# A change to a kernel

A Trainium2 kernel in Tile for eight cores. Each change is traced through the code before it is run; then its result is given, and at the end why.

## The inputs

From the reference program:

~~~python
D_MODEL = 1024
BATCH = 1
SEQ = 512
DEPTH = 1
HEAD_DIM = 64
NSA_HEADS = D_MODEL // 2 // HEAD_DIM
NSA_KV_GROUPS = 2
CMP_BLOCK = 32
CMP_STRIDE = 16
CMP_HIDDEN = 256
SEL_BLOCK = 64
SEL_TOPN = 16
NSA_WINDOW = 512
SWA_HEADS = D_MODEL // 2 // HEAD_DIM
SWA_KV_HEADS = 2
SWA_WINDOW = 128
REL_BUCKETS = 32
REL_MAX_DIST = 128
MEM_LEN = 256
XATTN_HEADS = 4
XATTN_HEAD_DIM = D_MODEL // XATTN_HEADS
D_FF = ((8 * D_MODEL // 3 + 127) // 128) * 128
NSA_WIDTH = NSA_HEADS * HEAD_DIM
NSA_KV_WIDTH = NSA_KV_GROUPS * HEAD_DIM
SWA_WIDTH = SWA_HEADS * HEAD_DIM
SWA_KV_WIDTH = SWA_KV_HEADS * HEAD_DIM
IN_WIDTH = NSA_WIDTH + 6 * NSA_KV_WIDTH + 3 * NSA_HEADS + SWA_WIDTH + 2 * SWA_KV_WIDTH + 2 * D_MODEL
Q_BLOCK = 128
EPS = 1e-6
NEG_INF = -1e30
FORCE = 1e4
kernel_name = 'hybrid_nsa_swa_sink_macaron_layer'
~~~

The reference program's inputs, by name, type and shape, before any split over the cores:

~~~text
x: bfloat16 [1, 512, 1024]
mem: bfloat16 [1, 256, 1024]
norm_ffn1: bfloat16 [1, 1024]
w1_gate: bfloat16 [1, 1024, 2816]
w1_up: bfloat16 [1, 1024, 2816]
w1_down: bfloat16 [1, 2816, 1024]
norm_mix: bfloat16 [1, 1024]
w_in: bfloat16 [1, 1024, 4120]
cmp_pe_k: bfloat16 [1, 32, 64]
cmp_w1_k: bfloat16 [1, 2048, 256]
cmp_w2_k: bfloat16 [1, 256, 64]
cmp_pe_v: bfloat16 [1, 32, 64]
cmp_w1_v: bfloat16 [1, 2048, 256]
cmp_w2_v: bfloat16 [1, 256, 64]
attn_sinks: bfloat16 [1, 8]
rel_bias: bfloat16 [32, 16]
w_up_a: bfloat16 [1, 512, 1024]
w_up_b: bfloat16 [1, 512, 1024]
w_out: bfloat16 [1, 1024, 1024]
norm_xattn: bfloat16 [1, 1024]
norm_mem: bfloat16 [1, 1024]
w_xq: bfloat16 [1, 1024, 1024]
w_xkv: bfloat16 [1, 1024, 2048]
w_xo: bfloat16 [1, 1024, 1024]
norm_ffn2: bfloat16 [1, 1024]
w2_gate: bfloat16 [1, 1024, 2816]
w2_up: bfloat16 [1, 1024, 2816]
w2_down: bfloat16 [1, 2816, 1024]
norm_final: bfloat16 [1024]
~~~

## The kernel

This version passes the check below. Parts that the changes do not touch are left out, as marked.

~~~python
import math
from contextlib import ExitStack
import numpy as np
import ml_dtypes
import concourse.bass as bass
from concourse import mybir
BF = mybir.dt.bfloat16
F32 = mybir.dt.float32
H = mybir.dt.float16
ACT = mybir.ActivationFunctionType
ALU = mybir.AluOpType
AX = mybir.AxisListType
GROUPS = [list(range(8))]
ALL = ("core_a", "core_b", "hbm")
D = 1024
EPS = 1e-6
NEG = -1e30
TABW = 1024
FS = 64.0
def input_shard_spec():
    return {
        "w1_gate": (None, None, ALL),
# ... lines 23 to 32 left out
def _bucket(d):
    d = np.maximum(d, 0)
    dm = np.maximum(d, 1).astype(np.float32)
    large = 16 + (np.log(dm / np.float32(16)) / np.float32(math.log(8.0)) * 16).astype(np.int32)
    large = np.minimum(large, 31)
    return np.where(d < 16, d, large)
# ... lines 39 to 54 left out
        for half in range(2):
# ... lines 56 to 58 left out
    for half in range(2):
# ... lines 60 to 62 left out
def kernel(tc, ins, outs):
    nc = tc.nc
    V, A, PE, G, SP = nc.vector, nc.scalar, nc.tensor, nc.gpsimd, nc.sync
# ... lines 66 to 69 left out
    W = {k: v[0] for k, v in ins.items() if len(v.shape) == 3}
    pid = nc.sync.partition_id()
    pidg = nc.gpsimd.partition_id()
    with ExitStack() as es:
# ... lines 74 to 76 left out
        dr = es.enter_context(tc.tile_pool(name="dr", bufs=1, space=bass.MemoryType.DRAM))
        pp = es.enter_context(tc.psum_pool(name="pp", bufs=6))
        pt = es.enter_context(tc.psum_pool(name="pt", bufs=2))
        def S(name, shape, dt=BF, tag=None, bufs=1):
            return sb.tile(shape, dt, name=name, tag=tag or name, bufs=bufs)
        def PS(shape, dt=F32):
            return pp.tile(shape, dt, name="ps", tag="ps")
        def PT(shape, dt=BF):
            return pt.tile(shape, dt, name="pst", tag="pst")
        def preload(f):
            A.preload_act_table(f)
        def fmaj(k):
            return W[k].rearrange("(k p) n -> p k n", p=128)
# ... lines 90 to 94 left out
        A.dma_start(out=rows1[:], in_=ins["norm_ffn1"][0].rearrange("(k p) -> k p", p=128))
        A.dma_start(out=cst[:, 0:128], in_=cst_d[:, 0:128])
        ident, idrev, rep, sel = cst[:, 0:128], cst[:, 128:256], cst[0:64, 256:512], cst[:, 512:536]
        def ffn_w(i, tag):
            t = S(f"wf{i}", [128, 8704], tag=tag)
            return (t[:, 0:2816].rearrange("p (k n) -> p k n", k=8), t[:, 2816:5632].rearrange("p (k n) -> p k n", k=8),
                    t[:, 5632:8704].rearrange("p (k n) -> p k n", k=3))
        def gu_load(i, wg, wu, h, n=4):
            for wt, k in ((wg, f"w{i}_gate"), (wu, f"w{i}_up")):
                SP.dma_start(out=wt[:, n * h:n * h + n, :], in_=fmaj(k)[:, n * h:n * h + n, :])
        def down_load(i, wd):
            SP.dma_start(out=wd[:, 0:2, :], in_=W[f"w{i}_down"][0:256, :].rearrange("(k p) n -> p k n", p=128))
            SP.dma_start(out=wd[0:96, 2, :], in_=W[f"w{i}_down"][256:352, :])
# ... lines 108 to 150 left out
        def wgs_load(j):
            SP.dma_start(out=wGs[:, :, j, :],
                         in_=W["w_in"][:, 2072 + D * j:2072 + D * j + D].rearrange("(k p) (c n) -> c p k n", p=128, c=8)[bass.ds(pid, 1)].squeeze(0))
        SP.dma_start(out=wAB[:, 0:4, 0:512], in_=win[:, 0:4, 0:512])
        fence_d = dr.tile([1, 256], BF, name="fence_d")
        fence_h = dr.tile([1, 256], H, name="fence_h")
        nf = [0]
        def fence(ap):
            SP.dma_start(out=(fence_d if ap.dtype == BF else fence_h)[0:1, 8 * nf[0]:8 * nf[0] + 8], in_=ap)
            nf[0] += 1
# ... lines 161 to 169 left out
        idh = S("idh", [128, 128], H)
# ... lines 171 to 177 left out
        def warm(n):
            ps = PT([128, 512], F32)
            for _ in range(n):
                PE.matmul(ps[:, 0:384], ident, cst[:, 0:384], start=True, stop=True)
# ... lines 182 to 184 left out
        for _ in range(8):
            PE.matmul(psz[:], wz[:, 0:128], wz[:], start=True, stop=True)
        def gcol(n):
            return gF[:, {3: 0, 1: 8, 2: 16, 4: 24, 5: 32}[n]:][:, 0:8]
        def sumsq(tiles, ss, t0):
            for t, xx in enumerate(tiles):
                junk = S(f"jk{nf[0]}{t0}{t}", [128, D], tag=f"jk{t % 2}")
                if t % 2 == 0:
                    A.activation(junk[:], xx, ACT.Square, accum_out=ss[:, t0 + t:t0 + t + 1])
                else:
                    V.scalar_tensor_tensor(junk[:], xx, 1.0, xx, ALU.mult, ALU.mult, accum_out=ss[:, t0 + t:t0 + t + 1])
        def rdiag(ss, n, nt):
            rt = S(f"rt{n}", [128, nt], F32)
            A.activation(rt[:], ss[:], ACT.Sqrt, bias=epst[:], scale=1.0 / D)
            rr = S(f"rr{n}", [128, nt], F32)
            V.reciprocal(rr[:], rt[:])
            dg = [wk.tile([128, 128], H, name=f"dg{t}", tag=f"dg{t}", bufs=1) for t in range(nt)]
            for t in range(nt):
                V.tensor_scalar(dg[t][:], ident, rr[:, t:t + 1], None, ALU.mult)
            return dg
# ... lines 205 to 210 left out
        NV = 5
        def xpose(a):
            for t in range(2):
                pv, pa = PS([128, NV, 128], BF), (PT if a else PS)([128, 8 - NV, 128], BF)
                for ft in range(8):
                    PE.transpose((pv[:, ft, :] if ft < NV else pa[:, ft - NV, :]), xa[a][:, t, 128 * ft:128 * ft + 128], ident)
                hv = hT[a].rearrange("p k (r t q) -> p t k q r", r=4, t=2)[:, t]
                for lo, hi in ([(0, 2), (2, NV)] if a == 0 and t == 1 else [(0, NV)]):
                    V.tensor_tensor(hv[:, lo:hi], pv[:, lo:hi].rearrange("p k (q r) -> p k q r", r=4),
                                    g1F[:, lo:hi].unsqueeze(2).unsqueeze(3).to_broadcast([128, hi - lo, 32, 4]), ALU.mult)
                for ft in range(NV, 8):
                    A.activation(hv[:, ft], pa[:, ft - NV, :].rearrange("p (q r) -> p q r", r=4), ACT.Copy, scale=g1F[:, ft:ft + 1])
        sizes = [128, 128, 96]
        act = [None, None]
        def gate_up(wg, wu, mov, ms, hooks=()):
            pg = {m: PS([128, 2, 256]) for m in ms}
            for k in range(8):
                if k >= 2 and k - 2 < len(hooks):
                    hooks[k - 2]()
                for m in ms:
                    for j, wt in enumerate((wg, wu)):
                        PE.matmul(pg[m][:sizes[m], j, :], wt[:, k, 128 * m:128 * m + sizes[m]], mov(k),
                                  start=(k == 0 and j == 0), stop=(k == 7), skip_group_check=True)
            return pg
        def silu(a, pg, ms, rb=None):
            zts, sgs = {}, {}
            for m in ms:
                z = sizes[m]
                sgs[m] = wk.tile([128, 256], H, name="sg", tag="sg", bufs=3)
                gate = pg[m][:z, 0, :]
                if rb is not None:
                    zts[m] = wk.tile([128, 2, 256], H, name="zt", tag="zt", bufs=3)
# ... lines 243 to 250 left out
        def down_mm(a, wd, fts):
            pss = [PS([128, 2, 256]) for _ in range(len(fts) // 2)]
            for ks in ((0, 1), (2,)):
                for n, ft in enumerate(fts):
                    for kk in ks:
                        PE.matmul(pss[n // 2][:, n % 2, :], wd[:sizes[kk], kk, 128 * ft:128 * ft + 128], act[a][:sizes[kk], kk, :],
                                  start=(kk == 0 and n % 2 == 0), stop=(kk == 2), skip_group_check=True)
            return pss
        def down_out(part, pss, nft=4):
            for n, ps in enumerate(pss):
                w = min(2, nft - 2 * n)
                dst = part[:, :, 2 * n:2 * n + w, :].rearrange("p s f i -> p f s i")
                src = ps[:, 0:w].rearrange("p f (s i) -> p f s i", s=8)
                if n % 2 == 0:
                    A.copy(dst, src)
                else:
                    V.tensor_copy(dst, src)
        def down_all(wd, split):
            tiles = [[PS([128, 2, 256]) for _ in range((n + 1) // 2)] for n in split]
            where = [(p, n) for p in range(2) for n in range(split[p])]
            for ks in ((0, 1), (2,)):
                for ft, (p, n) in enumerate(where):
                    for kk in ks:
                        PE.matmul(tiles[p][n // 2][:, n % 2, :], wd[:sizes[kk], kk, 128 * ft:128 * ft + 128], act[1][:sizes[kk], kk, :],
                                  start=(kk == 0 and n % 2 == 0), stop=(kk == 2), skip_group_check=True)
            return tiles
        def a2a(cc, recv, part, n):
            return cc.remote_dma_broadcast_einops(recv, part[:].rearrange("p s f i -> p s (f i)"),
                                                  remote_sem=cc.sems[n], rearrange="R p S f -> S p R f")
        def new_act(i):
            for a in range(2):
                act[a] = S(f"act{i}{a}", [128, 3, 256], H, tag=f"act{a}")
            last = i == 2 and [S("part2_10", [128, 8, 5, 32], H, tag="hT"), S("part2_11", [128, 8, 3, 32], H, tag="part11")]
            return [[S(f"part{i}_{a}{p}", [128, 8, 4, 32], H, tag=f"part{a}{p}") for p in range(2)] if i == 1 or a == 0 else last
                    for a in range(2)]
        def rsum(recv, first=None, res=None, cutf=4):
            out = []
            spans = [(0, cutf), (cutf, 8)]
            for lo, hi in spans:
                ps = PS([128, hi - lo, 32])
                if first is not None:
                    for ft in range(lo, hi):
                        PE.matmul(ps[:, ft - lo, :], first[:, 128 * ft:128 * ft + 128], ident[0:32, 0:32],
                                  start=(ft == lo), stop=False, skip_group_check=True)
                else:
                    PE.matmul(ps[:], idh[:], res[:, lo:hi, :], start=True, stop=False, skip_group_check=True)
                out.append(ps)
            for p in range(2):
                for q in range(8):
                    PE.matmul(out[p][:].rearrange("p f i -> p (f i)"), id32[:], recv[p][:, q, :],
                              start=False, stop=(q == 7), skip_group_check=True)
            return out
        tab = S("tab", [8, 2, TABW], tag="wxo")
        tabd = dr.tile([8, 2, TABW], BF, name="tabd")
        NK = [256, 512]
# ... lines 306 to 309 left out
        def mid_consts():
            gps = PT([128, 44])
            PE.transpose(gps[:], rows[:], ident[0:44, 0:44])
            V.tensor_copy(gT[:], gps[:])
            G.tensor_copy(gF[:, 0:8], gT[:, 0:8])
            G.tensor_scalar(gF[:, 8:16], gT[:, 8:16], 1.0 / 16, None, ALU.mult)
            G.tensor_scalar(gF[:, 16:24], gT[:, 16:24], 1.0 / 32, None, ALU.mult)
            G.tensor_scalar(gF[:, 24:32], gT[:, 24:32], 1.0 / 16, None, ALU.mult)
            G.tensor_scalar(gF[:, 32:40], gT[:, 32:40], 1.0 / 64, None, ALU.mult)
            G.tensor_copy(kcS[:, :, :, 62], gT[:, 40:44].rearrange("p (j m) -> p j m", j=2))
            G.memset(kcS[:, :, :, 63], 0.0)
        def mid_tab(w, hh):
            ps = PT([8, 512], F32)
            PE.matmul(ps[:], relp[:, 8 * w:8 * w + 8],
                      onehot[:, w * TABW + 512 * hh:w * TABW + 512 * hh + 512], start=True, stop=True)
            A.copy(tab[:, w, 512 * hh:512 * hh + 512], ps[:])
        G.tensor_copy(sinkf[:], sink_bf[:])
        G.tensor_copy(relp[:].rearrange("p (w h g) -> p w h g", w=2, h=4), relaug[:].rearrange("p (w g h) -> p w h g", w=2, g=2))
        G.tensor_scalar(nsink[:], sinkf[:], -1.0, None, ALU.mult)
        G.tensor_copy(idh[:], ident)
        G.tensor_scalar(id32[:], ident, FS, None, ALU.mult)
        xpose(0)
# ... lines 332 to 334 left out
        def stats(a):
            sumsq([xa[a][:, t, :] for t in range(2)], ss0, 2 * a)
        def stats0():
            stats(1)
            dgs.extend(rdiag(ss0, 0, 4))
            preload(ACT.Silu)
        def spread0():
            psr = PT([128, 4, 128], F32)
            for t in range(4):
                PE.matmul(psr[:, t, :], onesh[:], dgs[t][:], start=True, stop=True, skip_group_check=True)
            for a in range(2):
                V.tensor_copy(rrb[:, a, :].rearrange("p (r t q) -> p t q r", r=4, t=2),
                              psr[:, 2 * a:2 * a + 2, :].rearrange("p t (q r) -> p t q r", r=4))
        dgs = []
        mov1 = [lambda k, a=a: hT[a][:, k, :] for a in range(2)]
        stats(0)
        pg0 = gate_up(w1g, w1u, mov1[0], (0, 1, 2), [lambda: None, lambda: (xpose(1), stats0())] + [lambda: None] * 3 + [spread0])
        silu(0, pg0, (0, 1, 2), rrb[:, 0, :].rearrange("p (r i) -> p r i", r=8))
        pg1 = gate_up(w1g, w1u, mov1[1], (0,))
# ... lines 354 to 365 left out
        if True:
            es_c = ExitStack()
            cc = es_c.enter_context(tc.collective(replica_groups=GROUPS, shared_outs=[rv[0][0][:], rv[0][1][:], rv[1][0][:], rv[1][1][:], ka[:], va[0][:], va[1][:], big[:]], sems=12))
            inc = [None] * 12
            AI = {(0, 0): 0, (1, 0): 1, (0, 1): 10, (1, 1): 11}
            def down(a, wd, part, p):
                pss = down_mm(a, wd, [4 * p + f for f in range(4)])
                down_out(part[a][p], pss)
                n = AI[a, p]
                inc[n] = a2a(cc, rv[a][p][:], part[a][p], n)
            def get(a):
                for p in range(2):
                    cc.wait_inc(cc.sems[AI[a, p]], inc[AI[a, p]], acquire=[rv[a][p][:]])
            skip = lambda: None
            pg1 = gate_up(w1g, w1u, mov1[1], (1,), [mid_consts, skip, lambda: mid_tab(0, 0), skip, lambda: mid_tab(0, 1)])
            silu(1, pg1, (1,), rrb[:, 1, :].rearrange("p (r i) -> p r i", r=8))
            SP.dma_start(out=wAB[:, 4:8, 0:512], in_=win[:, 4:8, 0:512])
            down(0, w1d, part, 0)
            down(0, w1d, part, 1)
            fence(part[0][0][0:1, 7, 3, 0:8])
            for j in range(2):
                SP.dma_start(out=wkv[:, :, j, :],
                             in_=W["w_xkv"].rearrange("(k p) (j c n) -> c p k j n", p=128, j=2, c=8)[bass.ds(pid, 1), :, :, j, :].squeeze(0))
            sumsq(memt, ss3, 0)
            pg1 = gate_up(w1g, w1u, mov1[1], (2,), [lambda: mid_tab(1, 0), skip, skip, lambda: mid_tab(1, 1)])
            silu(1, pg1, (2,), rrb[:, 1, :].rearrange("p (r i) -> p r i", r=8))
            get(0)
# ... lines 393 to 396 left out
            def kvraw(a):
                ps = rsum(rv[a], xo_own[:, a, :])
                sq = wk.tile([128, 8, 32], BF, name="sq", tag="sq", bufs=1)
                for p in range(2):
                    sl = slice(4 * p, 4 * p + 4)
                    V.tensor_tensor(hr[a][p][:], ps[p][:], gcol(1)[:, sl].unsqueeze(2).to_broadcast([128, 4, 32]), ALU.mult)
                    A.activation(sq[:, sl, :], ps[p][:], ACT.Square)
                return ps, sq
            kowns = []
            def kproj(a, sq, nxt=None):
                psk = PS([128, 5, 32])
                for k0 in (0, 4):
                    for j, (wt, c0) in enumerate(cols):
                        for k in range(k0, k0 + 4):
                            PE.matmul(psk[:, j, :], wt[:, k, c0:c0 + 128], hr[a][k // 4][:, k % 4, :], start=(k == 0 and j == 0), stop=(k == 7),
                                      skip_group_check=True)
                    if k0 == 0:
                        psn = PT([128, 32], F32)
                        for k in range(8):
                            PE.matmul(psn[:], ones[:], sq[:, k, :], start=(k == 0), stop=(k == 7))
                rt = wk.tile([128, 32], F32, name="frt", tag="frt")
# ... lines 418 to 420 left out
                rr = wk.tile([128, 32], F32, name="frr", tag="frr")
                V.reciprocal(rr[:], rt[:])
                kown = wk.tile([128, 160], H, name="kown", tag="kown")
                V.tensor_tensor(kown[:].rearrange("p (j i) -> p j i", j=5), psk[:], rr[:].unsqueeze(1).to_broadcast([128, 5, 32]), ALU.mult)
                kowns.append(kown)
                inc[2 + 2 * a] = cc.remote_dma_broadcast_einops(ka[:, a], kown[:], remote_sem=cc.sems[2 + 2 * a], repeat="R p f -> S p R f")
                for p in range(2):
                    V.tensor_tensor(h2[:, a, 4 * p:4 * p + 4, :], hr[a][p][:], rr[:].unsqueeze(1).to_broadcast([128, 4, 32]), ALU.mult)
            def vproj(a):
                psv = PS([96, 128])
                for k in range(8):
                    for j, (wt, c0) in enumerate([(wAB, 896), (wAB, 1152), (wC, 664)]):
                        PE.matmul(psv[32 * j:32 * j + 32, :], h2[:, a, k, :], wt[:, k, c0:c0 + 128], start=(k == 0), stop=(k == 7),
                                  skip_group_check=True)
                vown = wk.tile([96, 128], H, name="vown", tag="vown")
                A.copy(vown[:], psv[:])
                inc[3 + 2 * a] = cc.remote_dma_broadcast_einops(va[a][:].rearrange("p t b c -> p (t b) c"), vown[:],
                                                                remote_sem=cc.sems[3 + 2 * a],
                                                                repeat="R (x i) c -> S (i R) x c", sizes={"i": 16, "x": 6})
            def keep(a, ps):
                for p in range(2):
                    A.activation(x1h[:, 4 * p:4 * p + 4, 32 * a:32 * a + 32], ps[p][:], ACT.Copy, scale=2.0)
# ... lines 443 to 445 left out
            for p in range(2):
                down_out(part[1][p], pd[p])
                inc[AI[1, p]] = a2a(cc, rv[1][p][:], part[1][p], AI[1, p])
            fence(part[1][1][0:1, 7, 3, 0:8])
            tap = tabd[:]
            for hd in range(4):
# ... lines 452 to 455 left out
            cw2 = S("cw2", [128, 2, 2, 64])
            for j, k in enumerate("kv"):
                SP.dma_start(out=cw1[:, j], in_=W[f"cmp_w1_{k}"].rearrange("(m p) n -> p m n", p=128))
                SP.dma_start(out=cw2[:, j], in_=W[f"cmp_w2_{k}"].rearrange("(m p) n -> p m n", p=128))
            memT = S("memT", [128, 8, 256], H)
            def mem_t(fts):
                for ft in fts:
                    ps = PS([128, 256])
                    for t in range(2):
                        PE.matmul(ps[:, 128 * t:128 * t + 128], memt[t][:, 128 * ft:128 * ft + 128], dg3[t][:], start=True, stop=True)
                    if ft % 2:
                        A.activation(memT[:, ft, :], ps[:], ACT.Copy, scale=gcol(3)[:, ft:ft + 1])
                    else:
                        V.tensor_scalar(memT[:, ft, :], ps[:], gcol(3)[:, ft:ft + 1], None, ALU.mult)
            kvo = S("kvo", [128, 512], H)
            def mem_k():
                ps = PS([128, 256])
                for k in range(8):
                    PE.matmul(ps[:], wkv[:, k, 0, :], memT[:, k, :], start=(k == 0), stop=(k == 7))
                A.copy(kvo[:, 0:256], ps[:])
            def mem_v(ps, t):
                for k in range(8):
                    PE.matmul(ps[:, 128 * t:128 * t + 128], memT[:, k, 128 * t:128 * t + 128], wkv[:, k, 1, :], start=(k == 0), stop=(k == 7))
# ... lines 479 to 490 left out
            for a in (0,):
                cc.wait_inc(cc.sems[2 + 2 * a], inc[2 + 2 * a], acquire=[ka[:, a]])
                cc.wait_inc(cc.sems[3 + 2 * a], inc[3 + 2 * a], acquire=[va[a][:]])
            V.tensor_copy(kmg[:].rearrange("p r (j i) -> p r j i", j=2)[:, :, :, 0:32], ka[:, 0, :, 0:64].rearrange("p r (j i) -> p r j i", j=2))
            for a in range(2):
                inc[6 + a] = cc.remote_dma_broadcast_einops(hB[:, a], h2[:, a].rearrange("p f i -> p (f i)"), remote_sem=cc.sems[6 + a],
                                                            repeat="R p f -> S p R f")
            cc.wait_inc(cc.sems[4], inc[4], acquire=[ka[:, 1]])
            cc.wait_inc(cc.sems[5], inc[5], acquire=[va[1][:]])
        qa = S("qa", [128, 2, 4, 32], H)
        qb = S("qb", [128, 2, 4, 32], H)
        def qproj(q, wt, c0):
            psq = PS([128, 4, 64])
            for m in range(4):
                for g in range(2):
                    for k in range(8):
                        PE.matmul(psq[64 * g:64 * g + 64, m, :], wt[:, k, c0 + 256 * g + 64 * m:c0 + 256 * g + 64 * m + 64], h2[:, :, k, :],
                                  start=(k == 0), stop=(k == 7))
            V.tensor_scalar(q[:], psq[:].rearrange("p m (a i) -> p a m i", a=2), 0.125, None, ALU.mult)
        fence(kowns[1][0:1, 0:8])
        wgs_load(1)
        KM = [(0, 0), (1, 0), (0, 1), (1, 1)]
        MK = [(0, 0), (0, 1), (1, 0), (1, 1)]
        def lin(wt, kk, src, order=KM, res=None, done=None, mid=None):
            out = [PS([128, 4, 64]) for _ in range(2)]
            if res is not None:
                for p in range(2):
                    PE.matmul(out[p][:].rearrange("p f i -> p (f i)"), idh[:], res[:, 4 * p:4 * p + 4, :].rearrange("p f i -> p (f i)"),
                              start=True, stop=False, skip_group_check=True)
            for n, (p, kh) in enumerate(order):
                if 4 * kh >= kk:
                    continue
                if n == 2 and mid is not None:
                    mid()
                for f in range(4):
                    for k in range(4 * kh, 4 * kh + 4):
                        PE.matmul(out[p][:, f, :], wt[:, k, 512 * p + 128 * f:512 * p + 128 * f + 128], src[:, k, :],
                                  start=(res is None and k == 0 and f == 0), stop=(k == kk - 1), skip_group_check=True)
                if done is not None and 4 * kh + 4 == kk:
                    done(p, out[p])
            return out
# ... lines 532 to 535 left out
        NMT = S("nmt", [128, 4, 4], F32)
        DEN = S("dent", [128, 4, 4], F32)
        SCT = S("sct", [128, 4, 4], F32)
        def kview(g, j, k0, k1):
            for h in range(2):
                i0, i1 = max(k0 // 8, 32 * h) - 32 * h, min(k1 // 8, 32 * h + 32) - 32 * h
                if i0 < i1:
                    yield 256 * h + 8 * i0 - k0, 8 * (i1 - i0), ka[64 * g:64 * g + 64, h, :, 32 * j + i0:32 * j + i1].rearrange("p r i -> p i r")
        def stage1(u):
# ... lines 545 to 547 left out
            n = NK[half] - k0
            ps = PS([128, 512])
            PE.matmul(ps[:, :n], idrev, bias[br == 3][g][:, 512 - n:512], start=True, stop=False, skip_group_check=True)
            for o, w, kv in kview(g, kj, k0, NK[half]):
                PE.matmul(ps[:, o:o + w], q[64 * g:64 * g + 64, half].rearrange("p m i -> p (m i)"), kv, start=False, stop=True,
                          skip_group_check=True)
            nm = NMT[:, hg, br:br + 1]
            V.tensor_reduce(nm, ps[:, :n], AX.X, ALU.max, negate=True)
            if br == 3:
                V.tensor_tensor(nm, nm, nsink[:, g:g + 1], ALU.min)
            P = wk.tile([128, 512], H, name="P", tag="P", bufs=3)
            A.activation(P[:, :n], ps[:, :n], ACT.Exp, bias=nm, accum_out=DEN[:, hg, br:br + 1])
            return P, n
        def stage2(u, P, n):
            nb = (n + 127) // 128
            w = min(n, 128)
            tp = PT([128, 4, 128], H)
            for b in range(nb):
                PE.transpose(tp[:w, b, :], P[:, 128 * b:128 * b + w], idh[:])
            pT = wk.tile([128, 4, 128], H, name="pT", tag="pT", bufs=3)
            if u[0] == 3:
                A.copy(pT[:w, :nb, :], tp[:w, :nb, :])
            else:
                V.tensor_copy(pT[:w, :nb, :], tp[:w, :nb, :])
            return pT, nb
        def stage3(u, pT, nb, oo):
            br, half, g = u
            for b in range(nb):
                if br == 0:
                    n = 15 if half == 0 else 31
                    PE.matmul(oo, pT[:n, b, :], vc[:n, g, :], start=True, stop=True, skip_group_check=True)
                else:
                    kb = KB0[half] // 128 if br == 3 else 0
                    PE.matmul(oo, pT[:, b, :], va[(kb + b) // 2][:, br - 1, (kb + b) % 2, 64 * g:64 * g + 64], start=(b == 0), stop=(b == nb - 1),
                              skip_group_check=True)
        def finish(o16, half, g, oT):
            for par in range(2):
                PE.matmul(oT[64 * par:64 * par + 64, 2 * g:2 * g + 2, 32 * half:32 * half + 32], o16[:],
                          idh[:].rearrange("p (a b i) -> p b a i", a=2, b=2)[:, par], start=True, stop=True, skip_group_check=True)
        oo = [PS([128, 6, 64]) for _ in range(2)]
        P_ = {}
        def s1(u):
            P_[u] = stage1(u)
        def tr(u):
            P_[u] = stage2(u, *P_[u])
        def ov(u):
            stage3(u, *P_[u], seg(u[1], u[0], u[2]))
        def seg(half, br, g):
            return oo[1 - half if br == 3 else half][:, 2 * br - 2 + g, :]
        o16s = [wk.tile([128, 64], H, name="o16", tag="o16", bufs=4) for _ in range(4)]
        es_o = [wk.tile([128, 2], F32, name="es_o", tag="es_o", bufs=2) for _ in range(2)]
        def swa(half):
            hs = slice(2 * half, 2 * half + 2)
            es_in = wk.tile([128, 2], F32, name="es_in", tag="es_in")
            V.tensor_tensor(es_in[:], NMT[:, hs, 3], sinkf[:], ALU.add)
            A.activation(es_o[half][:], es_in[:], ACT.Exp)
        def swa_out(half):
            hs = slice(2 * half, 2 * half + 2)
            V.tensor_tensor(SCT[:, hs, 3], DEN[:, hs, 3], es_o[half][:], ALU.add)
            V.reciprocal(SCT[:, hs, 3], SCT[:, hs, 3])
            for g in range(2):
                V.tensor_scalar(o16s[2 * half + g][:], seg(half, 3, g), SCT[:, 2 * half + g, 3:4], None, ALU.mult)
        qproj(qb, wC, 24)
        psg = PS([64, 24])
        for a in range(2):
            for k in range(8):
# ... lines 614 to 633 left out
        mkv = S("mkv", [128, 8, 512], H, tag="hT")
        gt = PS([128, 2, 24])
        for half in range(2):
            PE.matmul(gt[:, half, :], rep[:, 128 * half:128 * half + 128], gth[:], start=True, stop=True)
        s1((2, 0, 0))
        tr((1, 0, 0))
        psp = PS([128, 4, 64])
        for j in range(2):
            for ht in range(2):
                for m in range(2):
                    PE.matmul(psp[:, 2 * j + ht, :], cw1[:, j, m, 128 * ht:128 * ht + 128], kcS[:, j, m, :], start=(m == 0), stop=(m == 1))
        V.tensor_copy(cpart[:], psp[:])
        inc[8] = cc.remote_dma_broadcast_einops(cB, cpart[:].rearrange("p a n -> p (a n)"), remote_sem=cc.sems[8], repeat="R p f -> S p R f")
        late = []
        wup = S("wup", [128, 2, 4, D], tag="r1")
        wout = S("wout", [128, 8, D], tag="w1")
        wxq = S("wxq", [128, 8, D])
        wxo = S("wxo", [128, 8, D])
        rowsl = [(wup[:, j], k, i) for j, k in ((1, "w_up_b"), (0, "w_up_a")) for i in range(4)]
        rowsl += [(wt, k, i) for wt, k in ((wout, "w_out"), (wxq, "w_xq"), (wxo, "w_xo")) for i in range(8)]
        for n in range(0, 32, 3):
            grp = rowsl[n:n + 3]
            while grp:
# ... lines 657 to 659 left out
                grp = grp[c:]
            late.append(wt[0:1, i:i + 1, 0:8])
            if n < 30:
                fence(late[-2] if n else cpart[0:1, 0, 0:8])
        w2g, w2u, w2d = ffn_w(2, "w2")
        gu_load(2, w2g, w2u, 0)
        gsel = S("gsel", [128, 2, 24], F32)
        for half in range(2):
# ... lines 668 to 675 left out
        for half in range(2):
# ... lines 677 to 682 left out
        for a in range(2):
            cc.wait_inc(cc.sems[6 + a], inc[6 + a], acquire=[hB[:, a]])
        psx = {}
        def gate_part(j, h):
            if h == 0:
                psx[j] = PS([128, 2, 8, 32])
            for k in range(4 * h, 4 * h + 4):
                PE.matmul(psx[j][:], wGs[:, k, j, :], hB[:, :, :, 32 * k:32 * k + 32], start=(k == 0), stop=(k == 7))
            if h == 1:
                A.activation(gsh[:, :, 64 * j:64 * j + 64].rearrange("p r (a i) -> p a r i", a=2), psx[j][:], ACT.Tanh, scale=0.5)
# ... lines 693 to 699 left out
        ov((2, 0, 1))
        cc.wait_inc(cc.sems[8], inc[8], acquire=[cB])
        psh = PS([128, 4, 64])
        for r in range(8):
            PE.matmul(psh[:].rearrange("p a n -> p (a n)"), idh[:], cB[:, r, :], start=(r == 0), stop=(r == 7))
        s1((1, 1, 1))
        tr((3, 1, 1))
        ov((3, 1, 0))
        swa(1)
        pbias = S("pbias", [128, 4], F32)
        V.tensor_copy(pbias[:], psh[:, :, 62])
        hx = S("hx", [128, 4, 62], F32, tag="jk0")
        V.tensor_tensor(hx[:], psh[:, :, 0:62], pbias[:].unsqueeze(2).to_broadcast([128, 4, 62]), ALU.add)
        hu = S("hu", [128, 4, 62], F32, tag="jk1")
        s1((2, 1, 0))
        V.scalar_tensor_tensor(hu[:], hx[:], 0.044715, hx[:], ALU.mult, ALU.mult)
        V.scalar_tensor_tensor(hu[:], hu[:], 1.0, hx[:], ALU.add, ALU.mult)
        tr((1, 1, 0))
        hth = S("hth", [128, 4, 62], F32, tag="xown")
        A.activation(hth[:], hu[:], ACT.Tanh, scale=math.sqrt(2.0 / math.pi))
        hid = S("hid", [128, 4, 2, 31], H)
        V.scalar_tensor_tensor(hid[:].rearrange("p a g n -> p (a g n)"), hth[:].rearrange("p a n -> p (a n)"), 1.0,
                               hx[:].rearrange("p a n -> p (a n)"), ALU.add, ALU.mult)
        s1((2, 1, 1))
        ov((3, 1, 1))
        gate_part(1, 0)
        tr((1, 1, 1))
        ov((1, 1, 0))
        psc = PS([128, 31])
        for g in range(2):
            for ht in range(2):
                PE.matmul(psc[64 * g:64 * g + 64, :], cw2[:, 0, ht, :], hid[:, ht, g, :], start=(ht == 0), stop=(ht == 1))
        A.activation(kcT[:], psc[:], ACT.Copy, scale=0.5)
        psw = PS([31, 2, 64])
        for g in range(2):
            for ht in range(2):
                PE.matmul(psw[:, g, :], hid[:, 2 + ht, g, :], cw2[:, 1, ht, :], start=(ht == 0), stop=(ht == 1))
        A.activation(vc[:], psw[:], ACT.Copy, scale=0.5)
        gate_part(1, 1)
        inc[9] = cc.remote_dma_broadcast_einops(gall, gsh[:], remote_sem=cc.sems[9], rearrange="R p S f -> S p R f")
        cc.wait_inc(cc.sems[9], inc[9], acquire=[gall])
        es_c.close()
        V.reciprocal(SCT[:, 0:2, 1:3], DEN[:, 0:2, 1:3])
        V.tensor_tensor(SCT[:, 0:2, 1:3], SCT[:, 0:2, 1:3], gates[:, 0, 1:3].rearrange("p b g -> p g b"), ALU.mult)
        t1s = [wk.tile([128, 64], F32, name="t1", tag="t1", bufs=4) for _ in range(4)]
        t2s = [wk.tile([128, 64], F32, name="t2", tag="t2", bufs=4) for _ in range(4)]
        order = [(h, g) for h in range(2) for g in range(2)]
        def comb(half):
            for g in range(2):
                A.activation(t1s[2 * half + g][:], seg(half, 1, g), ACT.Copy, scale=SCT[:, 2 * half + g, 1:2])
            for g in range(2):
                V.scalar_tensor_tensor(t2s[2 * half + g][:], seg(half, 2, g), SCT[:, 2 * half + g, 2:3], t1s[2 * half + g][:], ALU.mult, ALU.add)
        swa_out(1)
        tr((2, 1, 0))
        psC = [PS([128, 2, 31]) for _ in range(2)]
        PC = wk.tile([128, 4, 32], H, name="PC", tag="PC", bufs=1)
        CN = [15, 31]
        for half in range(2):
            n = CN[half]
            b0 = 512 - NK[half] + 31
            for g in range(2):
                PE.matmul(psC[g][:, half, :n], idrev, bias[0][g][:, b0:b0 + 16 * (n - 1) + 1:16], start=True, stop=False, skip_group_check=True)
                PE.matmul(psC[g][:, half, :n], qa[64 * g:64 * g + 64, half].rearrange("p m i -> p (m i)"), kcT[64 * g:64 * g + 64, :n],
                          start=False, stop=True, skip_group_check=True)
        for half in range(2):
            n = CN[half]
            for g in range(2):
                V.tensor_reduce(NMT[:, 2 * half + g, 0:1], psC[g][:, half, :n], AX.X, ALU.max, negate=True)
        for half in range(2):
            n = CN[half]
            for g in range(2):
                hg = 2 * half + g
                A.activation(PC[:, hg, :n], psC[g][:, half, :n], ACT.Exp, bias=NMT[:, hg, 0:1], accum_out=DEN[:, hg, 0:1])
        tr((2, 1, 1))
        ov((1, 1, 1))
        oTBp = PS([128, 4, 64])
        for half in range(2):
            for g in range(2):
                finish(o16s[2 * half + g], half, g, oTBp)
        V.tensor_copy(oTb[:], oTBp[:])
        ov((2, 1, 0))
        comb(0)
        psv2 = PS([128, 256])
        mem_v(psv2, 0)
        ov((2, 1, 1))
        V.reciprocal(SCT[:, 2:4, 1:3], DEN[:, 2:4, 1:3])
        V.tensor_tensor(SCT[:, 2:4, 1:3], SCT[:, 2:4, 1:3], gates[:, 1, 1:3].rearrange("p b g -> p g b"), ALU.mult)
        tpC = PT([128, 4, 128], H)
        pTC = wk.tile([32, 4, 128], H, name="pTC", tag="pTC", bufs=1)
        for half in range(2):
            for g in range(2):
                PE.transpose(tpC[:CN[half], 2 * half + g, :], PC[:, 2 * half + g, :CN[half]], idh[:])
        V.tensor_copy(pTC[:15, 0:2, :], tpC[:15, 0:2, :])
        V.tensor_copy(pTC[:31, 2:4, :], tpC[:31, 2:4, :])
        mem_v(psv2, 1)
        V.reciprocal(SCT[:, :, 0], DEN[:, :, 0])
        V.tensor_tensor(SCT[:, :, 0].rearrange("p (a g) -> p a g", a=2), SCT[:, :, 0].rearrange("p (a g) -> p a g", a=2), gates[:, :, 0], ALU.mult)
        ooC = PS([128, 4, 64])
        for half in range(2):
            for g in range(2):
                PE.matmul(ooC[:, 2 * half + g, :], pTC[:CN[half], 2 * half + g, :], vc[:CN[half], g, :], start=True, stop=True,
                          skip_group_check=True)
        comb(1)
        A.copy(kvo[:, 256:512], psv2[:])
        preload(ACT.Sqrt)
        with tc.collective(replica_groups=GROUPS, shared_outs=[mkv[:]], sems=1) as cc:
            i2 = cc.remote_dma_broadcast_einops(mkv[:], kvo[:], remote_sem=cc.sems[0], repeat="R p f -> S p R f")
            cc.wait_inc(cc.sems[0], i2, acquire=[mkv[:]])
        mg = [S(f"mg{j}", [128, 8, 64], H) for j in range(2)]
        oTAp = []
        def last_o(p, ps):
            if p:
                return
            oTAp.append(PS([128, 4, 64]))
            for h, g in order:
                o16 = wk.tile([128, 64], H, name="o16", tag="o16", bufs=4)
                V.scalar_tensor_tensor(o16[:], ooC[:, 2 * h + g, :], SCT[:, 2 * h + g, 0:1], t2s[2 * h + g][:], ALU.mult, ALU.add)
                finish(o16, h, g, oTAp[0])
            V.tensor_copy(oTa[:], oTAp[0][:])
        psb = lin(wup[:, 1], 4, oTb, KM, None, last_o)
        for p in range(2):
            sl = slice(4 * p, 4 * p + 4)
            V.scalar_tensor_tensor(mg[1][:, sl, :], gall[:, sl, 64:128], 1.0, psb[p][:], ALU.add, ALU.mult)
        psa = lin(wup[:, 0], 4, oTa)
        mrg = S("mrg", [128, 8, 64], H)
        for p in range(2):
            sl = slice(4 * p, 4 * p + 4)
            V.scalar_tensor_tensor(mg[0][:, sl, :], gall[:, sl, 0:64], 1.0, psa[p][:], ALU.add, ALU.mult)
            V.tensor_tensor(mrg[:, sl, :], mg[0][:, sl, :], mg[1][:, sl, :], ALU.add)
        x2h = S("x2h", [128, 8, 64], H)
        x3h = S("x3h", [128, 8, 64], H)
        xg2 = S("xg2", [128, 8, 64], H, tag="hh", bufs=2)
        sq2 = wk.tile([128, 8, 64], BF, name="sq", tag="sq", bufs=1)
        def out2(p, ps):
            sl = slice(4 * p, 4 * p + 4)
            V.tensor_tensor(xg2[:, sl, :], ps[:], gcol(2)[:, sl].unsqueeze(2).to_broadcast([128, 4, 64]), ALU.mult)
            A.activation(sq2[:, sl, :], ps[:], ACT.Square, scale=0.5)
        ps2 = lin(wout, 8, mrg, MK, x1h, out2)
        xrt = S("xrt", [128, 2], F32)
        def stat2():
            psr = PT([128, 1], F32)
            for c in range(2):
                for k in range(8):
                    PE.matmul(psr[64 * c:64 * c + 64, :], sq2[:, k, :], ones[:, 0:1], start=(k == 0), stop=(k == 7))
            A.activation(xrt[:, 0:1], psr[:], ACT.Sqrt, bias=epst[:], scale=1.0 / D)
            preload(ACT.Exp)
            V.reciprocal(xrt[:, 1:2], xrt[:, 0:1])
        psq = lin(wxq, 8, xg2, mid=stat2)
        qxt = S("qx", [128, 8, 64], H, tag="mg0")
        qx = [qxt[:, 4 * p:4 * p + 4, :] for p in range(2)]
        V.tensor_copy(qx[0], psq[0][:])
        V.tensor_copy(qx[1], psq[1][:])
        rr2 = xrt[:, 1:2]
        pss = [PS([128, 256]) for _ in range(2)]
        for hd in range(4):
            for k in range(2):
                PE.matmul(pss[hd // 2][64 * (hd % 2):64 * (hd % 2) + 64, :], qx[hd // 2][:, 2 * (hd % 2) + k, :], mkv[:, 2 * hd + k, 0:256],
                          start=(k == 0), stop=(k == 1))
        warm(4)
        px, xm, xd = [], [], []
        pxt = S("px", [128, 2, 256], H, tag="mg1")
        for j in range(2):
            px.append(pxt[:, j, :])
            xm.append(S(f"xm{j}", [128, 1], F32))
            xd.append(S(f"xd{j}", [128, 2], F32))
            V.tensor_reduce(xm[j][:], pss[j][:], AX.X, ALU.max, negate=True)
            V.tensor_tensor(xm[j][:], xm[j][:], rr2, ALU.mult)
            A.activation(px[j], pss[j][:], ACT.Exp, bias=xm[j][:], scale=rr2, accum_out=xd[j][:, 0:1])
        for p in range(2):
            A.activation(x2h[:, 4 * p:4 * p + 4, :], ps2[p][:], ACT.Copy, scale=0.5)
        preload(ACT.Sqrt)
        pxTt = S("pxT", [128, 2, 2, 128], H, tag="mrg")
        pxT = [pxTt[:, j] for j in range(2)]
        for j in range(2):
            V.reciprocal(xd[j][:, 1:2], xd[j][:, 0:1])
            V.tensor_scalar(px[j], px[j], xd[j][:, 1:2], None, ALU.mult)
        for j in range(2):
            tp = PT([128, 2, 128], H)
            for t in range(2):
                PE.transpose(tp[:, t, :], px[j][:, 128 * t:128 * t + 128], idh[:])
            V.tensor_copy(pxT[j], tp[:])
            if j == 0:
                warm(1)
        warm(2)
        ox = S("ox", [128, 8, 64], H, tag="kvo")
        for j in range(2):
            pso = PS([128, 4, 64])
            for hd in (2 * j, 2 * j + 1):
                for dt in range(2):
                    for t in range(2):
                        PE.matmul(pso[:, 2 * (hd % 2) + dt, :], mkv[:, 2 * hd + dt, 256 + 128 * t:256 + 128 * t + 128],
                                  pxT[j][:, t, 64 * (hd % 2):64 * (hd % 2) + 64], start=(t == 0), stop=(t == 1))
            if j == 0:
                A.copy(ox[:, 0:4, :], pso[:])
            else:
                V.tensor_copy(ox[:, 4:8, :], pso[:])
        xg4 = [S(f"xg4{p}", [128, 4, 64], H) for p in range(2)]
        sq4 = wk.tile([128, 8, 64], BF, name="sq", tag="sq", bufs=1)
        def out3(p, ps):
            sl = slice(4 * p, 4 * p + 4)
            V.tensor_tensor(xg4[p][:], ps[:], gcol(4)[:, sl].unsqueeze(2).to_broadcast([128, 4, 64]), ALU.mult)
            A.activation(sq4[:, sl, :], ps[:], ACT.Square)
        hAt = S("hA", [128, 2, 8, 256], H, tag="wxq")
        hA = [hAt[:, p] for p in range(2)]
        rrA = S("rrA", [128, 8, 64], F32, tag="kmg")
        with tc.collective(replica_groups=GROUPS, shared_outs=[hAt[:], rrA[:]], sems=3) as cc:
            incs = []
            def out3x(p, ps):
                out3(p, ps)
                incs.append(cc.remote_dma_broadcast_einops(hA[p], xg4[p][:].rearrange("p f i -> p (f i)"),
                                                           remote_sem=cc.sems[p], repeat="R p f -> S p R f"))
                if p == 0:
                    fence(xg4[0][0:1, 3, 0:8])
                    gu_load(2, w2g, w2u, 1)
            ps3 = lin(wxo, 8, ox, MK, x2h, out3x)
            psr = PT([128, 64], F32)
            for k in range(8):
                PE.matmul(psr[:], ones[:], sq4[:, k, :], start=(k == 0), stop=(k == 7))
            rt4 = wk.tile([128, 64], F32, name="frt", tag="frt")
            A.activation(rt4[:], psr[:], ACT.Sqrt, bias=epss[:, 0:1], scale=1.0 / (256 * D))
            preload(ACT.Silu)
            rr4 = S("rr4", [128, 64], F32)
            V.reciprocal(rr4[:], rt4[:])
            ir = cc.remote_dma_broadcast_einops(rrA[:], rr4[:], remote_sem=cc.sems[2], repeat="R p f -> S p R f")
            for p in range(2):
                A.copy(x3h[:, 4 * p:4 * p + 4, :], ps3[p][:])
            warm(5)
            for p in range(2):
                cc.wait_inc(cc.sems[p], incs[p], acquire=[hA[p]])
            fence(hA[0][0:1, 7, 0:8])
            down_load(2, w2d)
            cc.wait_inc(cc.sems[2], ir, acquire=[rrA[:]])
        part = new_act(2)
        mov2 = [lambda k, a=a: hA[k // 4][:, :, 64 * (k % 4) + 32 * a:64 * (k % 4) + 32 * a + 32] for a in range(2)]
        rv2 = [[S(f"recv20{p}", [128, 8, 128], H, tag=f"rv0{p}") for p in range(2)],
               [S("recv210", [128, 8, 160], H, tag="wxo"), S("recv211", [128, 8, 96], H, tag="rv11")]]
        cutf = [4, 5]
        y = S("y", [128, 2, 8, 32], H, tag="mg0")
        fs = [[slice(0, 128 * cutf[a]), slice(128 * cutf[a], D)] for a in range(2)]
        ytt = [S(f"yt{a}", [32, D], tag=f"jk{a}") for a in range(2)]
        yt = [[ytt[a][:, f] for f in fs[a]] for a in range(2)]
        yat = [S(f"ya{a}", [32, 8 * D], tag=("r1", "w1")[a]) for a in range(2)]
        yv = [[yat[a][:, 8 * f.start:8 * f.stop].rearrange("p (r f) -> p r f", r=8) for f in fs[a]] for a in range(2)]
        ov = outs[0][0].rearrange("(a i r) d -> a i r d", a=2, r=8)
        pg = gate_up(w2g, w2u, mov2[0], (0, 1, 2))
        silu(0, pg, (0, 1, 2), rrA[:, :, 0:32])
        pg = gate_up(w2g, w2u, mov2[1], (0,))
        silu(1, pg, (0,), rrA[:, :, 32:64])
        with tc.collective(replica_groups=GROUPS, shared_outs=[rv2[0][0][:], rv2[0][1][:], rv2[1][0][:], rv2[1][1][:], yat[0][:], yat[1][:]], sems=8) as cc:
            inc2 = {}
            def down2(a, p):
                down_out(part[a][p], down_mm(a, w2d, [4 * p + f for f in range(4)]))
                send2(a, p)
            def send2(a, p):
                n = (0, 1, 4, 5)[2 * a + p]
                inc2[a, p] = (n, a2a(cc, rv2[a][p][:], part[a][p], n))
            def get2(a):
                for p in range(2):
                    n, i = inc2[a, p]
                    cc.wait_inc(cc.sems[n], i, acquire=[rv2[a][p][:]])
            def tail1(a):
                c = cutf[a]
                ps = rsum(rv2[a], None, x3h[:, :, 32 * a:32 * a + 32], c)
                sq = wk.tile([128, 8, 32], BF, name="sq", tag="sq", bufs=1)
                for p, sl in enumerate((slice(0, c), slice(c, 8))):
                    A.activation(sq[:, sl, :], ps[p][:], ACT.Square)
                    V.tensor_tensor(y[:, a, sl, :], ps[p][:], gcol(5)[:, sl].unsqueeze(2).to_broadcast([128, sl.stop - sl.start, 32]), ALU.mult)
                return sq
            def tail2(a, sq):
                c = cutf[a]
                ps = PS([32, 1])
                yps = [PT([32, 128 * n], H) for n in (c, 8 - c)]
                for p, (lo, hi) in enumerate(((0, c), (c, 8))):
                    for k in range(lo, hi):
                        PE.matmul(ps[:], sq[:, k, :], ones[:, 0:1], start=(k == 0), stop=(k == 7))
                    for k in range(lo, hi):
                        PE.transpose(yps[p][:, 128 * (k - lo):128 * (k - lo) + 128], y[:, a, k, :], idh[:])
                rt = wk.tile([32, 2], F32, name="yrt", tag="yrt")
                A.activation(rt[:, 0:1], ps[:], ACT.Sqrt, bias=epss[0:32, 1:2], scale=1.0 / (4096 * D))
# ... lines 979 to 981 left out
            def gather(a):
                iy = []
                for p in range(2):
                    n = (2, 3, 6, 7)[2 * a + p]
                    iy.append((n, cc.remote_dma_broadcast_einops(yv[a][p], yt[a][p], remote_sem=cc.sems[n], repeat="R p f -> S p R f")))
                for p in range(2):
                    cc.wait_inc(cc.sems[iy[p][0]], iy[p][1], acquire=[yv[a][p]])
            def store(a):
                for p in range(2):
                    (SP, (SP, A)[a])[p].dma_start(out=ov[a, :, :, fs[a][p]], in_=yv[a][p])
# ... lines 992 to 994 left out
            for m in (1, 2):
                pg = gate_up(w2g, w2u, mov2[1], (m,))
                silu(1, pg, (m,), rrA[:, :, 32:64])
            preload(ACT.Sqrt)
            pd = down_all(w2d, (5, 3))
# ... lines 1000 to 1012 left out
~~~

## The check

Each version is built for the chip and then run in the instruction-level simulator with its race detector on. The run must end, and the outputs must be finite and agree with the reference within bounds. A version can fail by a data race, a semaphore race, a deadlock, NaN or inf, wrong values, a read of memory that it has not written, or a refusal by the build. The simulator fills memory that was never written with NaN and refuses most reads of bytes that still belong to an earlier tile. Tile gives a tile its slot at its first write; tiles of one tag take their slots in the order in which the code first writes them, while other ready work may be reordered; a deadlock over slots is found when the kernel is built.

## Change 1, to the kernel above

~~~diff
--- before.py
+++ after.py
@@ -744,9 +744,10 @@
         t1s = [wk.tile([128, 64], F32, name="t1", tag="t1", bufs=4) for _ in range(4)]
         t2s = [wk.tile([128, 64], F32, name="t2", tag="t2", bufs=4) for _ in range(4)]
         order = [(h, g) for h in range(2) for g in range(2)]
-        def comb(half):
+        def comb_a(half):
             for g in range(2):
                 A.activation(t1s[2 * half + g][:], seg(half, 1, g), ACT.Copy, scale=SCT[:, 2 * half + g, 1:2])
+        def comb_v(half):
             for g in range(2):
                 V.scalar_tensor_tensor(t2s[2 * half + g][:], seg(half, 2, g), SCT[:, 2 * half + g, 2:3], t1s[2 * half + g][:], ALU.mult, ALU.add)
         swa_out(1)
@@ -778,19 +779,22 @@
                 finish(o16s[2 * half + g], half, g, oTBp)
         V.tensor_copy(oTb[:], oTBp[:])
         ov((2, 1, 0))
-        comb(0)
+        comb_a(0)
+        comb_v(0)
         psv2 = PS([128, 256])
         mem_v(psv2, 0)
         ov((2, 1, 1))
         V.reciprocal(SCT[:, 2:4, 1:3], DEN[:, 2:4, 1:3])
         V.tensor_tensor(SCT[:, 2:4, 1:3], SCT[:, 2:4, 1:3], gates[:, 1, 1:3].rearrange("p b g -> p g b"), ALU.mult)
+        comb_a(1)
         tpC = PT([128, 4, 128], H)
         pTC = wk.tile([32, 4, 128], H, name="pTC", tag="pTC", bufs=1)
         for half in range(2):
             for g in range(2):
                 PE.transpose(tpC[:CN[half], 2 * half + g, :], PC[:, 2 * half + g, :CN[half]], idh[:])
         V.tensor_copy(pTC[:15, 0:2, :], tpC[:15, 0:2, :])
-        V.tensor_copy(pTC[:31, 2:4, :], tpC[:31, 2:4, :])
+        A.copy(pTC[:31, 2:4, :], tpC[:31, 2:4, :])
+        comb_v(1)
         mem_v(psv2, 1)
         V.reciprocal(SCT[:, :, 0], DEN[:, :, 0])
         V.tensor_tensor(SCT[:, :, 0].rearrange("p (a g) -> p a g", a=2), SCT[:, :, 0].rearrange("p (a g) -> p a g", a=2), gates[:, :, 0], ALU.mult)
@@ -799,7 +803,6 @@
             for g in range(2):
                 PE.matmul(ooC[:, 2 * half + g, :], pTC[:CN[half], 2 * half + g, :], vc[:CN[half], g, :], start=True, stop=True,
                           skip_group_check=True)
-        comb(1)
         A.copy(kvo[:, 256:512], psv2[:])
         preload(ACT.Sqrt)
         with tc.collective(replica_groups=GROUPS, shared_outs=[mkv[:]], sems=1) as cc:
@@ -893,25 +896,33 @@
                 A.copy(ox[:, 0:4, :], pso[:])
             else:
                 V.tensor_copy(ox[:, 4:8, :], pso[:])
-        xg4 = [S(f"xg4{p}", [128, 4, 64], H) for p in range(2)]
+        xg4 = [S(f"xg4{q}", [128, 2, 64], H) for q in range(4)]
         sq4 = wk.tile([128, 8, 64], BF, name="sq", tag="sq", bufs=1)
-        def out3(p, ps):
-            sl = slice(4 * p, 4 * p + 4)
-            V.tensor_tensor(xg4[p][:], ps[:], gcol(4)[:, sl].unsqueeze(2).to_broadcast([128, 4, 64]), ALU.mult)
-            A.activation(sq4[:, sl, :], ps[:], ACT.Square)
-        hAt = S("hA", [128, 2, 8, 256], H, tag="wxq")
-        hA = [hAt[:, p] for p in range(2)]
+        hAt = S("hA", [128, 4, 8, 128], H, tag="wxq")
+        hA = [hAt[:, q] for q in range(4)]
         rrA = S("rrA", [128, 8, 64], F32, tag="kmg")
-        with tc.collective(replica_groups=GROUPS, shared_outs=[hAt[:], rrA[:]], sems=3) as cc:
+        with tc.collective(replica_groups=GROUPS, shared_outs=[hAt[:], rrA[:]], sems=5) as cc:
             incs = []
-            def out3x(p, ps):
-                out3(p, ps)
-                incs.append(cc.remote_dma_broadcast_einops(hA[p], xg4[p][:].rearrange("p f i -> p (f i)"),
-                                                           remote_sem=cc.sems[p], repeat="R p f -> S p R f"))
-                if p == 0:
-                    fence(xg4[0][0:1, 3, 0:8])
-                    gu_load(2, w2g, w2u, 1)
-            ps3 = lin(wxo, 8, ox, MK, x2h, out3x)
+            ps3 = []
+            for q in range(4):
+                ps = PS([128, 2, 64])
+                PE.matmul(ps[:].rearrange("p f i -> p (f i)"), idh[:], x2h[:, 2 * q:2 * q + 2, :].rearrange("p f i -> p (f i)"),
+                          start=True, stop=False, skip_group_check=True)
+                ps3.append(ps)
+            for q, ps in enumerate(ps3):
+                sl = slice(2 * q, 2 * q + 2)
+                for kh in range(2):
+                    for f in range(2):
+                        for k in range(4 * kh, 4 * kh + 4):
+                            PE.matmul(ps[:, f, :], wxo[:, k, 256 * q + 128 * f:256 * q + 128 * f + 128], ox[:, k, :],
+                                      start=False, stop=(k == 7), skip_group_check=True)
+                V.tensor_tensor(xg4[q][:], ps[:], gcol(4)[:, sl].unsqueeze(2).to_broadcast([128, 2, 64]), ALU.mult)
+                incs.append(cc.remote_dma_broadcast_einops(hA[q], xg4[q][:].rearrange("p f i -> p (f i)"),
+                                                           remote_sem=cc.sems[q], repeat="R p f -> S p R f"))
+                A.activation(sq4[:, sl, :], ps[:], ACT.Square)
+                if q % 2 == 0:
+                    fence(xg4[q][0:1, 1, 0:8])
+                    gu_load(2, w2g, w2u, 2 + q // 2, 2)
             psr = PT([128, 64], F32)
             for k in range(8):
                 PE.matmul(psr[:], ones[:], sq4[:, k, :], start=(k == 0), stop=(k == 7))
@@ -920,17 +931,17 @@
             preload(ACT.Silu)
             rr4 = S("rr4", [128, 64], F32)
             V.reciprocal(rr4[:], rt4[:])
-            ir = cc.remote_dma_broadcast_einops(rrA[:], rr4[:], remote_sem=cc.sems[2], repeat="R p f -> S p R f")
-            for p in range(2):
-                A.copy(x3h[:, 4 * p:4 * p + 4, :], ps3[p][:])
+            ir = cc.remote_dma_broadcast_einops(rrA[:], rr4[:], remote_sem=cc.sems[4], repeat="R p f -> S p R f")
+            for q in range(4):
+                A.copy(x3h[:, 2 * q:2 * q + 2, :], ps3[q][:])
             warm(5)
-            for p in range(2):
-                cc.wait_inc(cc.sems[p], incs[p], acquire=[hA[p]])
-            fence(hA[0][0:1, 7, 0:8])
+            for q in range(4):
+                cc.wait_inc(cc.sems[q], incs[q], acquire=[hA[q]])
+            fence(xg4[3][0:1, 1, 0:8])
             down_load(2, w2d)
-            cc.wait_inc(cc.sems[2], ir, acquire=[rrA[:]])
+            cc.wait_inc(cc.sems[4], ir, acquire=[rrA[:]])
         part = new_act(2)
-        mov2 = [lambda k, a=a: hA[k // 4][:, :, 64 * (k % 4) + 32 * a:64 * (k % 4) + 32 * a + 32] for a in range(2)]
+        mov2 = [lambda k, a=a: hA[k // 2][:, :, 64 * (k % 2) + 32 * a:64 * (k % 2) + 32 * a + 32] for a in range(2)]
         rv2 = [[S(f"recv20{p}", [128, 8, 128], H, tag=f"rv0{p}") for p in range(2)],
                [S("recv210", [128, 8, 160], H, tag="wxo"), S("recv211", [128, 8, 96], H, tag="rv11")]]
         cutf = [4, 5]
~~~

### Trace

1. Hunks in order.
- `comb` is split into `comb_a` (ScalarE: reads `oo` in PSUM, writes `t1s`) and `comb_v` (VectorE: reads `oo` and `t1s`, writes `t2s`).
- `comb_a(1)` moves up to just after the second `SCT[:, 2:4, 1:3]` multiply. `comb_v(1)` follows the `pTC` copies, and the second `pTC` copy goes from V to A. The late `comb(1)` is removed.
- `xg4` becomes four tiles [128,2,64]. `hAt` becomes [128,4,8,128] on tag `wxq`. The collective's sems go from 3 to 5.
- `lin(wxo, ...)` is replaced by four PSUM tiles of tag `ps`, each with its own matmuls, send and square. `fence` and `gu_load` run twice with n=2.
- The rrA send moves to sem 4. The `x3h` copies become four. The fence before `down_load` reads `xg4[3]`. `mov2` is reindexed.

2. Do the moved reads of `comb_a(1)` have their data? `seg(1, 1, g)` is `oo[1][:, g, :]`. Its writers are `ov((1, 1, 0))`, before `psc`, and `ov((1, 1, 1))`, after `tr((2, 1, 1))`. Both precede the new call. The scale `SCT[:, 2:4, 1]` is written by the reciprocal and multiply on the two lines just above. Nothing between the new place and the old one writes slot 1 of SCT; the later `SCT[:, :, 0]` is another column.

3. `comb_v(1)` reads `seg(1, 2, g)` = `oo[1][:, 2+g, :]`, written by `ov((2, 1, 0))` and `ov((2, 1, 1))`, both earlier. It also reads `t1s[2..3]`, written by `comb_a(1)`. It writes `t2s[2..3]`, first read in `last_o`, which still comes later. Tags `t1` and `t2` have 4 buffers for 4 tiles, so no slot is reused.

4. Does the split open a cycle between queues? A's `comb_a(1)` waits on V's SCT multiply, which precedes it. A's `pTC` copy waits on PE transposes of `PC`, written by earlier Exp activations. V's `comb_v(1)` waits on `comb_a(1)`. PE's `ooC` waits on both `pTC` copies. Every edge points back in code order, so there is no ring.

5. The new `A.copy(pTC[:31, 2:4, :], tpC[:31, 2:4, :])`: PSUM fp16 in, SBUF fp16 out. The PSUM page of the Trainium skill allows ScalarE a read of any dtype, and the narrow-write rule concerns PSUM outputs only. Rows 0 to 30 of columns 2 and 3 are written by the transposes with `CN[1]` = 31. V reads columns 0:2 of the same bank, which on hardware would collide if simultaneous. Tile tracks banks and orders two engines touching one bank of a tensor, so the copies serialize. The output slices of `pTC` are disjoint.

6. Does the ACT table change matter? `comb_a(1)` and the copy use Copy, a filler present in every set, and both stand before `preload(ACT.Sqrt)`.

7. PSUM slots for `ps3`. Pool `pp` has 6. Before it, the tag order is `ps2` (2), `psq` (2), `pss` (2), `pso` (2), then four `ps3`. `ps2` is freed by the `x2h` copies along with `out2`; `psq` by the `qx` copies; `pss` by reduce and Exp; `pso` by the `ox` copies. None of those readers needs `ps3`. Four `ps3` tiles plus two `pso` make 6, and `pso` frees without `ps3`. `psr` comes from `pt`.

8. After it, `gate_up` wants three slots while four `ps3` may be live, leaving two. The `ps3` readers are the `xg4` multiply, the square and `A.copy(x3h...)`, all coded before `gate_up` and independent of it. The slots come free, hence no deadlock.

9. Accumulation in `ps3`. Each tile has its own bank: 2·64·4 = 512 B. The identity matmul with `start=True` covers all 128 columns, setting their bits. All 16 later matmuls use `start=False` and add. The four seeds are issued before any product, but `first_mm` clears only its own bank, so they do not disturb one another. `x2h` slices 2q:2q+2 are complete before, being written by the two ScalarE copies from `ps2`.

10. Indices by hand. q=0: output features at wxo columns 0 and 128. q=1: 256 and 384. q=3: 768 and 896, ending at 1024. k runs 0–3 for f=0 and f=1, then 4–7 for both; every pair gets eight products. `sl` is 0:2, 2:4, 6:8, with `gcol(4)` and `sq4` matching. All eight `sq4` chunks are written before the `psr` loop reads them.

11. Gather layout. `hA[q]` is [8,128] per partition, and the sent row is (f,i) with 64·f+i. `mov2` at k=0 reads `hA[0]` from 0+32a; k=3 reads `hA[1]` from 64+32a; k=7 reads `hA[3]` at 96:128 for a=1. Feature block k = 2q+f holds. Bytes: 4·8·128·2 = 8192, as 2·8·256·2 was, inside `wxq`'s 16384.

12. Semaphores: sends on 0..3, rrA on 4, `sems=5`. Each has one increment source per peer and one wait with its own `incs[q]`; `acquire` over q=0..3 covers all of `hAt`, and `rrA` is acquired after. No count is shared between two sends.

13. Weight loads: existing `gu_load(2, w2g, w2u, 0)` fills k 0:4. q=0 calls h=2, n=2: 4:6. q=2 calls h=3, n=2: 6:8. All eight blocks are loaded before `gate_up`.

14. Fences: slots are 256/8 = 32. The printed calls number 1+1+1+10 before this point, and now 3 rather than 2, so 16. Lines left out may hold more and are not guessed at. The source `xg4[q][0:1, 1, 0:8]` is fp16, goes to `fence_h`, and is written by the multiply above. Dropping the `hA[0]` fence removes only pacing for `down_load`, since `w2d` is ordered by its own tile, and `hA` readers still have the four waits.

15. SBUF: `xg4` is 4·256 B against 2·512 B, a growth of nothing or a little padding. No old name `out3`, `out3x` or `xg4[p]` is left in the printed lines.

16. Weighing: no fault was found. The riskiest new access is the four simultaneous `ps3` banks, closed by the `x3h` copies, coded before the next `ps` tiles, and by the private bank of each seed. Second is the A/V pair on `tpC`, closed by bank tracking. The forecast is a pass.

Verdict before the run: it passes the check (chance of passing: 90 in 100).

### Result

The version passed the check.

## Why change 1 passed

A near version produced NaN or inf:

~~~text
concourse.bass_interp.WorkerFailure: Worker process crashed during simulation: 7 (exit code 1)
Worker 7 raised bass_rust.NonfiniteError: rr4_1898 has 1 nan elements, 12.5%
~~~

From that version to this one:

~~~diff
--- before.py
+++ after.py
@@ -938,5 +938,5 @@
             for q in range(4):
                 cc.wait_inc(cc.sems[q], incs[q], acquire=[hA[q]])
-            fence(rr4[0:1, 0:4].bitcast(H))
+            fence(xg4[3][0:1, 1, 0:8])
             down_load(2, w2d)
             cc.wait_inc(cc.sems[4], ir, acquire=[rrA[:]])
~~~

The place most easily broken is the pacing copy before `down_load(2, w2d)`. `fence` picks its scratch by dtype, and `fence_h` takes float16. The passing line is `fence(xg4[3][0:1, 1, 0:8])`: eight true float16 numbers, written by the `V.tensor_tensor(xg4[q][:], ...)` multiply above it.

The near version used `fence(rr4[0:1, 0:4].bitcast(H))`. `rr4` is F32, so four words become eight halves. The low half of each word is mantissa bits, which can form a float16 NaN pattern though the F32 number is finite. The message fits: `rr4_1898 has 1 nan elements, 12.5%`, and 1 of 8 is 12.5%, while 1 of the 64 F32 columns would be about 1.6%. The message does not name the instruction, but the fence copy is the only line that differs between the two versions, and its view of `rr4` has eight elements. That only worker 7 is shown fits a fault that depends on data.

The deciding rule, which the message's count of eight elements shows: the simulator tests the elements read in the view's dtype. No printed line reads `fence_h` back, so the NaN would not reach an output.

The rest of the change holds: each `ps3` tile is seeded with `start=True` in its own bank and adds 16 products, and `mov2` reads `hA[k // 2]` as the four sends lay it out.

On a chip. No chip run of this version is shown, and a pass in the simulator leaves that open.

The trace in hindsight. The forecast was right. Steps 9 to 12 decided it: private banks for the four seeds, the recut `hA` layout, and one semaphore per send. Step 14 reached the fence lines, and one of its facts, a float16 source, is what the near version lacks (`rr4` is also written before its fence, by `V.reciprocal`); it did not say that a bitcast source could fail. Its count of 16 printed fences is right: 3 + 10 + 3. The result settles the slot question of steps 7 and 8 and the bank sharing on `tpC` in step 5 for the simulator. Step 14's total stays open on left-out lines, yet the pass shows that no fence broke the check.

To carry over. When a dummy copy used only for ordering gets a new source, check that the bytes are finite in the dtype of the view: a float32 tile bitcast to float16 can hold NaN patterns. A source that is natively of that dtype and already written avoids this.
